# A change to a kernel

A Trainium2 kernel in Tile. Each change is traced through the code before it is run; then its result is given, and at the end why.

## The inputs

From the reference program:

~~~python
D_MODEL = 1024
BATCH = 1
SEQ = 1024
DEPTH = 1
HEAD_DIM = 64
SWA_Q_HEADS = 8
SWA_KV_HEADS = 2
SWA_GROUP = SWA_Q_HEADS // SWA_KV_HEADS
WINDOW = 128
FOX_HEADS = 4
MLA_HEADS = 4
MLA_Q_RANK = 256
MLA_KV_RANK = 128
MLA_NOPE_DIM = 64
MLA_ROPE_DIM = 32
MLA_V_DIM = 64
ROPE_THETA = 10000.0
REL_BUCKETS = 32
REL_MAX_DIST = 128
D_FF = 2816
CONV_WIDTH = 3
Q_BLOCK = 128
EPS = 1e-6
NEG_INF = -1e30
SWA_WIDTH = SWA_Q_HEADS * HEAD_DIM
FOX_WIDTH = FOX_HEADS * HEAD_DIM
MLA_WIDTH = MLA_HEADS * MLA_V_DIM
MIX_WIDTH = SWA_WIDTH + FOX_WIDTH + MLA_WIDTH
SWA_COLS = (SWA_Q_HEADS + 2 * SWA_KV_HEADS) * HEAD_DIM
FOX_COLS = 3 * FOX_HEADS * HEAD_DIM + FOX_HEADS
MLA_COLS = MLA_Q_RANK + MLA_KV_RANK + MLA_ROPE_DIM
IN_COLS = SWA_COLS + FOX_COLS + MLA_COLS
MLA_QK_DIM = MLA_NOPE_DIM + MLA_ROPE_DIM
kernel_name = "hymba_swa_fox_mla_convffn_trunk"
_drawn_inputs = setup_inputs
def setup_inputs(seed: int = 0) -> dict:
    key = jax.random.key(seed)
    ks = jax.random.split(key, 20)
    L, D = DEPTH, D_MODEL
    f32 = jnp.float32
    def nrm(k, shape, scale):
        return jax.random.normal(k, shape, f32) * scale
    def gain(k, shape):
        return 1.0 + 0.05 * jax.random.normal(k, shape, f32)
    return {
        "x": jax.random.normal(ks[0], (BATCH, SEQ, D), f32),
        "attn_pre_norm": gain(ks[1], (L, D)),
        "w_in": nrm(ks[2], (L, D, IN_COLS), D ** -0.5),
        "forget_bias": 2.0 + 0.5 * jax.random.normal(ks[3], (L, FOX_HEADS), f32),
        "swa_sinks": nrm(ks[4], (L, SWA_Q_HEADS), 0.5),
        "rel_bias": nrm(ks[5], (REL_BUCKETS, SWA_Q_HEADS), 0.5),
        "q_latent_norm": gain(ks[6], (L, MLA_Q_RANK)),
        "w_uq": nrm(ks[7], (L, MLA_Q_RANK, MLA_HEADS * MLA_QK_DIM), MLA_Q_RANK ** -0.5),
        "kv_latent_norm": gain(ks[8], (L, MLA_KV_RANK)),
        "w_ukv": nrm(ks[9], (L, MLA_KV_RANK, MLA_HEADS * (MLA_NOPE_DIM + MLA_V_DIM)), MLA_KV_RANK ** -0.5),
        "group_norm": gain(ks[10], (L, MIX_WIDTH)),
        "w_out": nrm(ks[11], (L, MIX_WIDTH, D), MIX_WIDTH ** -0.5),
        "attn_post_norm": gain(ks[12], (L, D)),
        "ffn_pre_norm": gain(ks[13], (L, D)),
        "w_up": nrm(ks[14], (L, D, 2 * D_FF), D ** -0.5),
        "conv_w": nrm(ks[15], (L, CONV_WIDTH, 2 * D_FF), CONV_WIDTH ** -0.5),
        "conv_b": nrm(ks[16], (L, 2 * D_FF), 0.02),
        "w_down": nrm(ks[17], (L, D_FF, D), D_FF ** -0.5),
        "ffn_post_norm": gain(ks[18], (L, D)),
    }
def setup_inputs(seed=0):
    import zlib
    import numpy as np
    out = dict(_drawn_inputs(seed))
    spreads = {}
    factors = {'swa_sinks': 8.0, 'q_latent_norm': 2.715, 'conv_b': 3.423}
    for name, (base, spread) in spreads.items():
        noise = np.random.default_rng([zlib.crc32(name.encode()), seed]).standard_normal(out[name].shape)
        drawn = base * np.exp(spread * noise) if base else spread * noise
        out[name] = __import__('jax').numpy.asarray(drawn.astype(out[name].dtype))
    for name, factor in factors.items():
        out[name] = (out[name] * factor).astype(out[name].dtype)
    return out
~~~

## The kernel

This version passes the check below.

~~~python
from contextlib import ExitStack
import numpy as np
import concourse.bass as bass
import concourse.tile as tile
from concourse import mybir
from concourse._compat import with_exitstack
F32 = mybir.dt.float32
F32R = mybir.dt.float32r
BF16 = mybir.dt.bfloat16
AF = mybir.ActivationFunctionType
ALU = mybir.AluOpType
AX = mybir.AxisListType
PSUM = bass.MemoryType.PSUM
DRAM = bass.MemoryType.DRAM
P = 128
SEQ = 1024
D = 1024
NT = SEQ // P
NK = D // P
DFF = 2816
NC2 = DFF // P
EPS = 1e-6
NEG = -1e30
RATIO = 1.5
RATIO2 = 1.05
SLOTS = 42
@with_exitstack
def trunk_kernel(ctx: ExitStack, tc: tile.TileContext, a: dict, out: bass.AP):
    nc = tc.nc
    V, A, G, T = nc.vector, nc.scalar, nc.gpsimd, nc.tensor
    cst = ctx.enter_context(tc.tile_pool(name="cst", bufs=1))
    slots = ctx.enter_context(tc.tile_pool(name="slots", bufs=SLOTS))
    small = ctx.enter_context(tc.tile_pool(name="small", bufs=6))
    dram = ctx.enter_context(tc.tile_pool(name="dram", bufs=1, space=DRAM))
    ps2 = ctx.enter_context(tc.tile_pool(name="ps2", bufs=2, space=PSUM))
    ps1 = ctx.enter_context(tc.tile_pool(name="ps1", bufs=2, space=PSUM))
    def S(name, dt=F32, shape=(P, 1024), tag="s", bufs=None):
        return slots.tile(list(shape), dt, tag=tag, name=name, bufs=bufs)
    def sm(name, w, dt=F32):
        return small.tile([P, w], dt, tag=f"sm{w}", name=name)
    def bank(name, tag="mm", shape=(P, 512)):
        return ps1.tile(list(shape), F32, tag=tag, name=name)
    def banks(name, shape=(P, 1024)):
        return ps2.tile(list(shape), F32, tag="sc", name=name)
    def load(dst, src):
        dst = dst.bitcast(F32) if dst.dtype == F32R else dst
        src = src.bitcast(F32) if src.dtype == F32R else src
        nc.sync.dma_start(out=dst, in_=src)
    def const(name, shape, src, dt=F32):
        t = cst.tile(list(shape), dt, name=name)
        load(t, src)
        return t
    def blk(i, n=P):
        return slice(i * n, (i + 1) * n)
    def rstd(dst, ssq, n):
        w = ssq.shape[-1]
        v = sm("var", w)
        V.tensor_scalar(out=v, in0=ssq, scalar1=1.0 / n, scalar2=EPS, op0=ALU.mult, op1=ALU.add)
        G.tensor_tensor(out=dst, in0=v, in1=mhalf[:, 0:w], op=ALU.pow)
    def square_sum(dst, src):
        j = small.tile([P, 1024], BF16, tag="junk", name="junk", bufs=1)
        A.activation(j[:, 0:src.shape[-1]], src, AF.Square, accum_out=dst)
    def copy_hi(dst, src, eng):
        if eng is V:
            V.tensor_copy(dst, src)
        else:
            A.copy(dst, src)
    def sub(dst, x, hi, eng=None):
        (eng or G).tensor_tensor(out=dst, in0=x, in1=hi.bitcast(F32), op=ALU.subtract)
    def mm3(ps, lh, ll, rh, rl, start, stop):
        T.matmul(ps, lhsT=lh, rhs=rh, start=start, stop=False)
        T.matmul(ps, lhsT=lh, rhs=rl, start=False, stop=False)
        T.matmul(ps, lhsT=ll, rhs=rh, start=False, stop=stop)
    KF0, QF0, CKV, CQ, KF1, QF1, KA, VA, QA = 0, 1, 2, 3, 5, 6, 7, 8, 9
    TG = 292
    wkeys = []
    for i in (KF0, QF0):
        wkeys.append((("ct", i), a["wqk"][i], 1024))
    for j in range(4):
        wkeys.append((("tg", j), a["wtg"][j], 2 * TG))
    for i in (KF1, QF1, CKV, CQ, CQ + 1):
        wkeys.append((("ct", i), a["wqk"][i], 1024))
    wkeys.append((("ukv", 0), a["w_ukv"], 512))
    wkeys.append((("uq", 0), a["w_uq"], 1024))
    for i in (KA, VA, QA, QA + 1, QA + 2, QA + 3):
        wkeys.append((("ct", i), a["wqk"][i], 1024))
    for k in (4, 5, 6, 7, 0, 1, 2, 3):
        wkeys.append((("wo", k), a["w_out"][k], 1024))
    wkeys.append((("up", 0), a["w_up"][0], 1024))
    wkeys.append((("up", NC2), a["w_up"][NC2], 1024))
    for g in range(NC2 // 2):
        i = 2 * g + 1
        wkeys.append((("up", i), a["w_up"][i], 1024))
        wkeys.append((("up", NC2 + i), a["w_up"][NC2 + i], 1024))
        if i + 1 < NC2:
            wkeys.append((("up", i + 1), a["w_up"][i + 1], 1024))
        wkeys.append((("dn", i - 1), a["w_down"][i - 1], 1024))
        wkeys.append((("dn", i), a["w_down"][i], 1024))
        if i + 1 < NC2:
            wkeys.append((("up", NC2 + i + 1), a["w_up"][NC2 + i + 1], 1024))
    windex = {k[0]: j for j, k in enumerate(wkeys)}
    wraw, wsp = {}, {}
    wpos = [0, 0]
    def w_ahead(ld, sp):
        while wpos[0] < min(ld, len(wkeys)):
            key, src, n = wkeys[wpos[0]]
            wpos[0] += 1
            wraw[key] = S("wraw")
            load(wraw[key][:, 0:n], src)
        while wpos[1] < min(sp, len(wkeys)):
            key, src, n = wkeys[wpos[1]]
            wpos[1] += 1
            raw = wraw.pop(key)[:, 0:n]
            hi, lo = S("wh", F32R), S("wl", F32R)
            if key[0] == "wo":
                g = g_grp[:, key[1]:key[1] + 1]
                A.activation(hi[:, 0:n], raw, AF.Identity, scale=g)
                V.scalar_tensor_tensor(out=lo[:, 0:n], in0=raw, scalar=g, in1=hi[:, 0:n].bitcast(F32),
                                       op0=ALU.mult, op1=ALU.subtract)
            else:
                copy_hi(hi[:, 0:n], raw, V if key[0] in ("dn", "tg") else A)
                sub(lo[:, 0:n], raw, hi[:, 0:n])
            wsp[key] = (hi, lo)
    def W(key, ld=3, sp=2):
        j = windex[key]
        w_ahead(j + ld, j + sp)
        return wsp[key]
    pp = const("pp", [P, 27], a["pp"])
    g_pre, g_ql, g_kvl, g_grp, g_ffn = (pp[:, 0:8], pp[:, 8:10], pp[:, 10:11], pp[:, 11:19], pp[:, 19:27])
    mhalf = cst.tile([P, 8], F32, name="mhalf")
    V.memset(mhalf, -0.5)
    ones = cst.tile([P, P], F32, name="ones")
    V.memset(ones, 1.0)
    zero = cst.tile([P, P], F32, name="zero")
    V.memset(zero, 0.0)
    rst = cst.tile([P, NT], F32, name="rst")
    den = cst.tile([P, NT, 16], F32, name="den")
    ident = cst.tile([P, P], F32, name="ident")
    hTh = [S(f"hTh{k}", F32R) for k in range(NK)]
    hTl = [S(f"hTl{k}", F32R) for k in range(NK)]
    R = S("R")
    def load_xT(c):
        cs = blk(c, 512)
        for k2 in range(NK // 2):
            raw = S("xTraw", F32, (P, 2, 512))
            load(raw, a["xT"][:, 2 * k2:2 * k2 + 2, cs])
            for kk in range(2):
                k = 2 * k2 + kk
                A.activation(hTh[k][:, cs], raw[:, kk], AF.Identity, scale=g_pre[:, k:k + 1])
                V.scalar_tensor_tensor(out=hTl[k][:, cs], in0=raw[:, kk], scalar=g_pre[:, k:k + 1],
                                       in1=hTh[k][:, cs].bitcast(F32), op0=ALU.mult, op1=ALU.subtract)
    def row_stats(c):
        ssq = sm("ssq4", 4)
        for tt in range(4):
            xt = S("xt")
            load(xt, a["x"][blk(4 * c + tt), :])
            square_sum(ssq[:, tt:tt + 1], xt)
        rstd(rst[:, 4 * c:4 * c + 4], ssq, D)
        A.copy(R[:, blk(c, 512)], along_free(rst[:, 4 * c:4 * c + 4]))
    def along_free(r):
        ps = bank("bps", "tp")
        for tt in range(4):
            dg = small.tile([P, P], F32, tag="dg", name="dg", bufs=2)
            V.tensor_scalar(out=dg, in0=ident, scalar1=r[:, tt:tt + 1], scalar2=None, op0=ALU.mult)
            T.matmul(ps[:, blk(tt)], lhsT=ones, rhs=dg, start=True, stop=True)
        return ps
    def ct_mm(ps, i, c):
        wh, wl = W(("ct", i))
        cs = blk(c, 512)
        for k in range(NK):
            mm3(ps, wh[:, blk(k)], wl[:, blk(k)], hTh[k][:, cs], hTl[k][:, cs], k == 0, k == NK - 1)
    ctmp = {}
    def ct_evac(ps, i, c):
        if c == 0:
            ctmp[i] = S(f"ct{i}")
        V.tensor_tensor(out=ctmp[i][:, blk(c, 512)], in0=ps, in1=R[:, blk(c, 512)], op=ALU.mult)
        if c == 1 and i not in (VA, CKV, CQ, CQ + 1):
            load(cd[i], ctmp[i])
    cd = dram.tile([13, P, SEQ], F32, name="cd")
    vfd = dram.tile([NT, P, 256], F32, name="vfd")
    mvd = dram.tile([NT, P, 256], F32, name="mvd")
    mqd = dram.tile([4, P, SEQ], F32, name="mqd")
    mkd = dram.tile([2, P, SEQ], F32, name="mkd")
    krd = dram.tile([64, SEQ], F32, name="krd")
    fqd = dram.tile([4, 4, SEQ], F32, name="fqd")
    fkd = dram.tile([4, 4, SEQ], F32, name="fkd")
    bd = dram.tile([8, 384], F32, name="bd")
    x2d = dram.tile([SEQ, D], F32, name="x2d")
    w_ahead(1, 1)
    load_xT(0)
    load(ident, a["ident"])
    w_ahead(6, 6)
    pk, pq = banks("pk"), banks("pq")
    ct_mm(pk[:, 0:512], KF0, 0)
    row_stats(0)
    ct_mm(pq[:, 0:512], QF0, 0)
    ct_evac(pk[:, 0:512], KF0, 0)
    ct_evac(pq[:, 0:512], QF0, 0)
    vecs = cst.tile([P, 12], F32, name="vecs")
    load(vecs, a["vecs"].broadcast_to([P, 12]))
    fb, sink = vecs[:, 0:4], vecs[:, 4:12]
    load_xT(1)
    one_r = S("one_r")
    V.memset(one_r[0:8, :], 1.0)
    load(fqd[2:4].rearrange("j h c -> (j h) c"), one_r[0:8, :])
    load(fkd[0:2].rearrange("j h c -> (j h) c"), one_r[0:8, :])
    def tg_mm(ps, t):
        w = [W(("tg", j), 1, 1) for j in range(4)]
        for k in range(NK):
            wh, wl = w[k // 2]
            cs = blk(k % 2, TG)
            mm3(ps[:, 0:TG], hTh[k][:, blk(t)], hTl[k][:, blk(t)], wh[:, cs], wl[:, cs], k == 0, k == NK - 1)
    Z = cst.tile([P, 4, NT], F32, name="Z")
    kr = S("kr", F32, (P, NT, 32))
    def tg1(t):
        ps = bank("pstg")
        tg_mm(ps, t)
        vt = S("vt")
        A.mul(vt[:, 0:TG], ps[:, 0:TG], rst[:, t:t + 1])
        G.tensor_copy(kr[:, t, :], vt[:, 260:292])
        V.tensor_tensor(out=Z[:, :, t], in0=vt[:, 256:260], in1=fb, op=ALU.add)
        load(vfd[t], vt[:, 0:256])
    for t in range(4):
        tg1(t)
    row_stats(1)
    ct_mm(pk[:, 512:1024], KF0, 1)
    ct_mm(pq[:, 512:1024], QF0, 1)
    ct_evac(pk[:, 512:1024], KF0, 1)
    ct_evac(pq[:, 512:1024], QF0, 1)
    for t in range(4, NT):
        tg1(t)
    identb = const("identb", [P, P], a["identb"], BF16)
    maskb = const("maskb", [P, P], a["maskb"], BF16)
    nsink = cst.tile([P, 8], F32, name="nsink")
    V.tensor_scalar(out=nsink, in0=sink, scalar1=-1.0, scalar2=None, op0=ALU.mult)
    def forget():
        triu = S("triu")
        load(triu[:, 0:P], a["triu"])
        z = Z.rearrange("p h t -> p (h t)")
        e = sm("fe", 32)
        V.scalar_tensor_tensor(out=e, in0=z, scalar=-1.0, in1=z, op0=ALU.mult, op1=ALU.min)
        A.activation(e, e, AF.Exp)
        A.activation(e, e, AF.Ln, bias=ones[:, 0:1])
        lf = sm("flf", 32)
        V.scalar_tensor_tensor(out=lf, in0=z, scalar=0.0, in1=e, op0=ALU.min, op1=ALU.subtract)
        pf = sm("fpf", 32)
        lf3 = lf.rearrange("p (h t) -> p h t", t=NT)
        pf3 = pf.rearrange("p (h t) -> p h t", t=NT)
        V.memset(pf, 0.0)
        for t in range(1, NT):
            V.tensor_tensor(out=pf3[:, :, t], in0=pf3[:, :, t - 1], in1=lf3[:, :, t - 1], op=ALU.add)
        ps = bank("fps", "tp")
        T.matmul(ps[0:32, 0:P], lhsT=lf, rhs=triu[:, 0:P], start=True, stop=False)
        T.matmul(ps[0:32, 0:P], lhsT=pf, rhs=ones, start=False, stop=True)
        fr = S("fr", F32R, (P, 4, P))
        A.mul(fr[0:32, 0], ps[0:32, 0:P], 8.0)
        V.scalar_tensor_tensor(out=fr[0:32, 1], in0=ps[0:32, 0:P], scalar=8.0, in1=fr[0:32, 0].bitcast(F32),
                               op0=ALU.mult, op1=ALU.subtract)
        for j in range(2):
            V.tensor_scalar(out=fr[0:32, 2 + j], in0=fr[0:32, j].bitcast(F32), scalar1=-1.0, scalar2=None, op0=ALU.mult)
            load(fqd[j].rearrange("h (t c) -> (h t) c", c=P), fr[0:32, j])
            load(fkd[2 + j].rearrange("h (t c) -> (h t) c", c=P), fr[0:32, 2 + j])
    forget()
    def rope_k():
        cs = S("ropecs")
        load(cs[:, 0:512], a["ropetok"])
        cos = cs[:, 0:256].rearrange("p (t j) -> p t j", t=NT)[:, :, 0:16]
        sin = cs[:, 256:512].rearrange("p (t j) -> p t j", t=NT)[:, :, 0:16]
        d = S("krdup", F32, (P, NT, P))
        tmp = S("krt")
        t1, t2 = kr[:, :, 0:16], kr[:, :, 16:32]
        u = [tmp[:, blk(j)].rearrange("p (t j) -> p t j", t=NT) for j in range(4)]
        for o_, x_, y_ in ((u[0], t1, cos), (u[1], t2, sin), (u[2], t1, sin), (u[3], t2, cos)):
            V.tensor_tensor(out=o_, in0=x_, in1=y_, op=ALU.mult)
        for b in (0, 32):
            V.tensor_tensor(out=d[:, :, b:b + 16], in0=u[0], in1=u[1], op=ALU.subtract)
            V.tensor_tensor(out=d[:, :, b + 16:b + 32], in0=u[2], in1=u[3], op=ALU.add)
        kt = S("krT")
        for c in range(2):
            tp = bank("tpk", "tp")
            for tt in range(4):
                T.transpose(tp[0:64, blk(tt)], d[:, 4 * c + tt, 0:64], ident)
            A.copy(kt[0:64, blk(c, 512)], tp[0:64])
        load(krd, kt[0:64, :])
    lat = {}
    def mla_lat(js, n, c):
        cs = blk(c, 512)
        if c == 0:
            for j in js:
                lat[j] = (S("lath", F32R), S("latl", F32R))
        ps = bank("psl", "tp")
        sq = [S("lsq", F32, (P, 2, 512)) for j in js]
        for x, j in enumerate(js):
            A.activation(sq[x][:, 0], ctmp[j][:, cs], AF.Square)
            T.matmul(ps, lhsT=ones, rhs=sq[x][:, 0], start=x == 0, stop=x == len(js) - 1)
        d = S("ld", F32, (P, 4, P))
        V.tensor_tensor(out=d, in0=ps.rearrange("p (t c) -> p t c", c=P),
                        in1=ident.rearrange("p (o c) -> p o c", o=1).broadcast_to([P, 4, P]), op=ALU.mult)
        q, r = sm("lq", 4), sm("lr", 4)
        V.tensor_reduce(out=q, in_=d, axis=AX.X, op=ALU.add)
        rstd(r, q, n)
        rb = along_free(r)
        for x, j in enumerate(js):
            g = g_kvl if j == CKV else g_ql[:, j - CQ:j - CQ + 1]
            m = sq[x][:, 1]
            V.scalar_tensor_tensor(out=m, in0=ctmp[j][:, cs], scalar=g, in1=rb, op0=ALU.mult, op1=ALU.mult)
            A.copy(lat[j][0][:, cs], m)
            sub(lat[j][1][:, cs], m, lat[j][0][:, cs])
        if c == 1 and len(js) == 2:
            lat["tab"] = S("tab")
            load(lat["tab"], a["tab"])
    def mla_k(h2):
        wh, wl = W(("ukv", 0))
        kt = S("mkt")
        for c in range(2):
            ps = bank("psmk")
            mm3(ps, wh[:, blk(h2)], wl[:, blk(h2)], lat[CKV][0][:, blk(c, 512)], lat[CKV][1][:, blk(c, 512)], True, True)
            copy_hi(kt[:, blk(c, 512)], ps, A)
        load(mkd[h2], kt)
    def mla_v(t2):
        wh, wl = W(("ukv", 0))
        ps = bank("psmv")
        for j in range(2):
            t = 2 * t2 + j
            mm3(ps[:, blk(j, 256)], lat[CKV][0][:, blk(t)], lat[CKV][1][:, blk(t)], wh[:, 256:512], wl[:, 256:512], True, True)
        vt = S("mvt", F32, (P, 2, 256))
        copy_hi(vt[:, :, :].rearrange("p j c -> p (j c)"), ps, V)
        load(mvd[2 * t2:2 * t2 + 2].rearrange("j p c -> p j c"), vt)
    def mla_q(h):
        wh, wl = W(("uq", 0))
        qt = S("mqt")
        for c in range(2):
            ps = bank("psmq")
            for j in range(2):
                ws = slice(j * 512 + h * P, j * 512 + (h + 1) * P)
                mm3(ps, wh[:, ws], wl[:, ws], lat[CQ + j][0][:, blk(c, 512)], lat[CQ + j][1][:, blk(c, 512)], j == 0, j == 1)
            V.tensor_tensor(out=qt[:, blk(c, 512)], in0=ps, in1=lat["tab"][:, blk(c, 512)], op=ALU.mult)
        load(mqd[h], qt)
    def dup(src, name):
        t = S(name)
        load(t[0:64, :], src)
        load(t[64:128, :], src)
        return t
    heads = {}
    vals = {}
    def values(key, h, src):
        if h % 2 == 0:
            vr = S("vr", F32, (P, NT, P))
            load(vr, src[:, :, 64 * h:64 * h + 128].rearrange("t p c -> p t c"))
            for e in range(2):
                v = S("v", F32R, (P, NT, P))
                es = blk(e, 64)
                A.copy(v[:, :, 0:64], vr[:, :, es])
                sub(v[:, :, 64:128], vr[:, :, es], v[:, :, 0:64])
                vals[key, h + e] = v
        return vals[key, h]
    def fox_prep(h):
        rows = blk(h % 2, 64)
        raw = dup(cd[(KF0, KF1)[h // 2], rows, :], "fkr")
        kk, kl = S("fk", F32R), S("fkl", F32R)
        copy_hi(kk, raw, A)
        sub(kl[0:64, :], raw[0:64, :], kk[0:64, :])
        load(kl[64:68, :], fkd[:, h, :])
        raw = dup(cd[(QF0, QF1)[h // 2], rows, :], "fqr")
        q2, qf = S("fq", F32R), S("fqf", F32R)
        copy_hi(q2, raw, V)
        load(qf[0:64, :], q2[0:64, :])
        load(qf[64:68, :], fqd[:, h, :])
        sub(q2[64:128, :], raw[64:128, :], q2[64:128, :])
        heads["f", h] = dict(passes=[(q2, 128, kk), (qf, 68, kl)], v=values("f", h, vfd), scale=0.125,
                             k=h // 2, e=h % 2, d=8 + h)
    def mla_prep(h):
        raw = S("mkr")
        load(raw[0:64, :], mkd[h // 2, blk(h % 2, 64), :])
        load(raw[64:128, :], krd)
        kh, kl = S("mkh", F32R), S("mkl", F32R)
        copy_hi(kh, raw, A)
        sub(kl, raw, kh)
        raw = S("mqr")
        load(raw, mqd[h])
        qh, ql = S("mqh", F32R), S("mql", F32R)
        copy_hi(qh, raw, V)
        sub(ql, raw, qh)
        heads["m", h] = dict(passes=[(qh, 128, kh), (ql, 128, kh), (qh, 128, kl)], v=values("m", h, mvd),
                             scale=96.0 ** -0.5, k=2 + h // 2, e=h % 2, d=12 + h)
    oBC = {}
    def pt_evac(tp):
        pt = S("pt", F32R, (P, 2, 512), tag="pt", bufs=2)
        A.copy(pt[:, 0], tp)
        sub(pt[:, 1], tp, pt[:, 0], V)
        return pt
    def add_halves(dst, src, e):
        es, xs = blk(e, 64), blk(1 - e, 64)
        t = small.tile([P, 256], F32, tag="ot", name="ot", bufs=3)
        tv = t if len(src.shape) == 2 else t.rearrange("p (a b) -> p a b", b=P)
        A.copy(tv[es], src[xs])
        V.tensor_tensor(out=dst[es], in0=src[es], in1=tv[es], op=ALU.add)
    def dense_A(hd, pr):
        passes, scale = hd["passes"], hd["scale"]
        res = []
        sc = None
        for ii in range(2):
            i = 2 * pr + ii
            n = (i + 1) * P
            off = 0
            if n > 512 or ii == 0:
                sc = banks("scd")
            if n <= 512:
                off = 512 * ii
            elif n == 640:
                off = 128
            c0 = 0
            while c0 < n:
                c1 = min(n, (off + c0) // 512 * 512 + 512 - off)
                for x, (ql, rows, kl) in enumerate(passes):
                    T.matmul(sc[:, off + c0:off + c1], lhsT=ql[0:rows, blk(i)], rhs=kl[0:rows, c0:c1],
                             start=x == 0, stop=x == len(passes) - 1)
                    if c1 == n and x == 0:
                        T.matmul(sc[:, off + n - P:off + n], lhsT=identb, rhs=maskb, start=False, stop=False)
                c0 = c1
            s = sc[:, off:off + n]
            mx, nm = sm("mx", 1), sm("nm", 1)
            V.tensor_reduce(out=mx, in_=s, axis=AX.X, op=ALU.max)
            V.tensor_scalar(out=nm, in0=mx, scalar1=-scale, scalar2=None, op0=ALU.mult)
            p = S("pd", tag="p", bufs=4)
            A.activation(p[:, 0:n], s, AF.Exp, bias=nm, scale=scale, accum_out=den[:, i, hd["d"]:hd["d"] + 1])
            res.append(p)
        return res
    def dense_B(hd, pr, pp_):
        acc = bank("accd")
        for jp in range(pr + 1):
            tp = bank("tpd", "tp")
            for jj in range(2):
                j = 2 * jp + jj
                for ii in range(2):
                    src = zero if j > 2 * pr + ii else pp_[ii][:, blk(j)]
                    T.transpose(tp[:, blk(2 * jj + ii)], src, ident)
            pt = pt_evac(tp)
            for jj in range(2):
                j = 2 * jp + jj
                for x in range(2):
                    T.matmul(acc[:, 0:256], lhsT=hd["v"][:, j], rhs=pt[:, x, blk(jj, 256)],
                             start=j == 0 and x == 0, stop=j == 2 * pr + 1 and x == 1)
        if pr not in oBC:
            oBC[pr] = S(f"oBC{pr}", F32, (P, 4, 256))
        add_halves(oBC[pr][:, hd["k"]], acc[:, 0:256], hd["e"])
    bias = [None, None]
    def bias_line():
        rb = sm("rb", 8)
        load(rb[0:32], a["rel_bias"])
        ol = S("oh")
        load(ol[0:32, 0:384], a["ohl"])
        ml = S("ml")
        load(ml[0:8, 0:384], a["mline"])
        ps = bank("bps", "tp")
        T.matmul(ps[0:8, 0:384], lhsT=rb[0:32], rhs=ol[0:32, 0:384], start=True, stop=True)
        V.tensor_tensor(out=ml[0:8, 0:384], in0=ps[0:8, 0:384], in1=ml[0:8, 0:384], op=ALU.add)
        load(bd, ml[0:8, 0:384])
    def make_bias():
        jr = S("jr")
        load(jr[:, 0:128], a["antid"])
        base = bd[0:1, 0:1]
        for g in range(2):
            br = S("br", F32, (P, 4, 256))
            for h in range(4):
                src = bass.AP(tensor=base.tensor, offset=base.offset + (4 * g + h) * 384, ap=[[1, P], [1, 256]])
                load(br[:, h], src)
            b = S(f"bias{g}")
            for hf in range(2):
                bp = bank("bps2", "tp")
                T.matmul(bp, lhsT=jr[:, 0:128], rhs=br[:, 2 * hf:2 * hf + 2], start=True, stop=True)
                A.copy(b[:, blk(hf, 512)], bp)
            bias[g] = b.rearrange("p (h k) -> p h k", h=4)
    va = []
    def swa_values():
        va.extend(S(f"va{g}", F32R, (P, NT, P)) for g in range(2))
        for c in range(2):
            tp = bank("tpv", "tp", (P, 4, P))
            for tt in range(4):
                T.transpose(tp[:, tt], ctmp[VA][:, blk(4 * c + tt)], ident)
            for g in range(2):
                ts_ = blk(c, 4)
                src = tp[:, :, blk(g, 64)]
                A.copy(va[g][:, ts_, 0:64], src)
                sub(va[g][:, ts_, 64:128], src, va[g][:, ts_, 0:64], V)
    swk = []
    def swa_keys():
        kl = S("skl", F32R)
        for g in range(2):
            raw = dup(cd[KA, blk(g, 64), :], "skr")
            kk = S("sk", F32R)
            copy_hi(kk, raw, A)
            sub(kl[blk(g, 64), :], raw[blk(g, 64), :], kk[blk(g, 64), :])
            swk.append((kk, kl))
    swq = {}
    def swa_q(n):
        raw = S("sqr", F32, (P, 8, P))
        src = cd[QA:QA + 4].rearrange("j (e r) c -> r (j e) c", e=2)[:, :, blk(n)]
        load(raw[0:64], src)
        load(raw[64:128], src)
        q = S("sq", F32R, (P, 8, P))
        copy_hi(q, raw, V)
        for g in range(2):
            rows, cols = blk(1 - g, 64), blk(g, 4)
            sub(q[rows, cols], raw[rows, cols], q[rows, cols])
        swq[n] = q
    def swa_A(n, g):
        kk, kl = swk[g]
        q = swq[n]
        sc = banks("scs", (P, 4, 256))
        k0 = 0 if n else 128
        ks = slice((n - 1) * P + k0, (n + 1) * P)
        for h in range(4):
            T.matmul(sc[:, h, k0:], lhsT=q[:, 4 * g + h], rhs=kk[:, ks], start=True, stop=False)
            T.matmul(sc[:, h, k0:], lhsT=q[blk(g, 64), 4 * g + h], rhs=kl[blk(g, 64), ks], start=False, stop=True)
        p = S("ps", F32, (P, 4, 256), tag="p", bufs=4)
        V.scalar_tensor_tensor(out=p[:, :, k0:], in0=sc[:, :, k0:], scalar=0.125, in1=bias[g][:, :, k0:],
                               op0=ALU.mult, op1=ALU.add)
        mx, nm, es = sm("mx4", 4), sm("nm4", 4), sm("es4", 4)
        gs = blk(g, 4)
        V.tensor_reduce(out=mx, in_=p[:, :, k0:], axis=AX.X, op=ALU.max)
        V.scalar_tensor_tensor(out=nm, in0=mx, scalar=-1.0, in1=nsink[:, gs], op0=ALU.mult, op1=ALU.min)
        V.tensor_tensor(out=es, in0=sink[:, gs], in1=nm, op=ALU.add)
        A.activation(es, es, AF.Exp)
        for h in range(4):
            A.activation(p[:, h, k0:], p[:, h, k0:], AF.Exp, bias=nm[:, h:h + 1],
                         accum_out=den[:, n, 4 * g + h:4 * g + h + 1])
        V.tensor_tensor(out=den[:, n, gs], in0=den[:, n, gs], in1=es, op=ALU.add)
        return p
    def swa_B(n, g, p, oA):
        acc = bank("accs", "mm", (P, 4, P))
        ws = (0, 1) if n else (1,)
        for w in ws:
            tp = bank("tps", "tp")
            for h in range(4):
                T.transpose(tp[:, blk(h)], p[:, h, blk(w)], ident)
            pt = pt_evac(tp)
            for x in range(2):
                T.matmul(acc, lhsT=va[g][:, n - 1 + w], rhs=pt[:, x], start=w == ws[0] and x == 0, stop=w == 1 and x == 1)
        for e in range(2):
            add_halves(oA[:, blk(g, 2)], acc[:, e::2], e)
    tokT = {}
    def mixed1(t, part, oA=None):
        on = S("on", F32, (P, 512))
        hs = blk(part, 8)
        rd = sm("rden", 8)
        V.reciprocal(rd, den[:, t, hs])
        tp = bank("tpo", "tp")
        for j in range(4):
            T.transpose(tp[:, blk(j)], oA[:, j] if part == 0 else oBC[t // 2][:, j, blk(t % 2)], ident)
        V.tensor_tensor(out=on.rearrange("p (h c) -> p h c", c=64), in0=tp.rearrange("p (h c) -> p h c", c=64),
                        in1=rd.rearrange("p (h o) -> p h o", o=1).broadcast_to([P, 8, 64]), op=ALU.mult)
        gs = (slice(0, 512),) if part == 0 else (slice(0, 256), slice(256, 512))
        sq, r = sm("gsq", len(gs)), sm("gr", len(gs))
        for j, g in enumerate(gs):
            square_sum(sq[:, j:j + 1], on[:, g])
        rstd(r, sq, 512 // len(gs))
        for j, g in enumerate(gs):
            V.tensor_scalar(out=on[:, g], in0=on[:, g], scalar1=r[:, j:j + 1], scalar2=None, op0=ALU.mult)
        tokT[t, part] = on
    def mixed2(t, part):
        on = tokT[t, part]
        o = S("ohl", F32R, (P, 2, 4, P))
        tp = bank("tpo2", "tp")
        for j in range(4):
            T.transpose(tp[:, blk(j)], on[:, blk(j)], ident)
        copy_hi(o[:, 0], tp, A)
        sub(o[:, 1], tp, o[:, 0], V)
        tokT[t, part] = o
    zt, h2z = {}, {}
    def out_proj(t, part):
        o = tokT[t, part]
        wo = [W(("wo", (4 + k) % 8), 1, 1) for k in range(NK)]
        wo = wo[4:] if part == 0 else wo[:4]
        if part == 1:
            zt[t] = S("z")
        z = zt[t]
        for hf in range(2):
            hs = blk(hf, 512)
            ps = bank("pso")
            for k in range(4):
                mm3(ps, o[:, 0, k], o[:, 1, k], wo[k][0][:, hs], wo[k][1][:, hs], k == 0, k == 3)
            if part == 1:
                copy_hi(z[:, hs], ps, A)
            else:
                V.tensor_tensor(out=z[:, hs], in0=ps, in1=z[:, hs], op=ALU.add)
    def post(t):
        z = zt.pop(t)
        xt = S("xr")
        load(xt, a["x"][blk(t), :])
        sq, r = sm("zsq", 1), sm("zr", 1)
        square_sum(sq, z)
        rstd(r, sq, D)
        V.scalar_tensor_tensor(out=z, in0=z, scalar=r, in1=gpost, op0=ALU.mult, op1=ALU.mult)
        (V if t >= NT - 2 else G).tensor_tensor(out=z, in0=z, in1=xt, op=ALU.add)
        load(x2d[blk(t), :], z)
        sq2, r2 = sm("zsq", 1), sm("zr", 1)
        square_sum(sq2, z)
        rstd(r2, sq2, D)
        V.tensor_scalar(out=z, in0=z, scalar1=r2, scalar2=None, op0=ALU.mult)
        h2z[t] = z
    h2h, h2l = {}, {}
    def h2_T(c):
        for k2 in range(NK // 2):
            hi, lo = S("h2h", F32R, (P, 2, 512)), S("h2l", F32R, (P, 2, 512))
            h2h[c, k2], h2l[c, k2] = hi, lo
            for kk in range(2):
                k = 2 * k2 + kk
                tp = bank("tph", "tp")
                for tt in range(4):
                    T.transpose(tp[:, blk(tt)], h2z[4 * c + tt][:, blk(k)], ident)
                g = g_ffn[:, k:k + 1]
                A.activation(hi[:, kk], tp, AF.Identity, scale=g)
                V.scalar_tensor_tensor(out=lo[:, kk], in0=tp, scalar=g, in1=hi[:, kk].bitcast(F32),
                                       op0=ALU.mult, op1=ALU.subtract)
    psu = {}
    def up_mm(i, c):
        wh, wl = W(("up", i))
        if c == 0:
            psu[i] = banks("psu")
        for k in range(NK):
            mm3(psu[i][:, blk(c, 512)], wh[:, blk(k)], wl[:, blk(k)], h2h[c, k // 2][:, k % 2], h2l[c, k // 2][:, k % 2],
                k == 0, k == NK - 1)
    fill = []
    def fill_ct(i):
        def f(c):
            ps = bank("psct")
            ct_mm(ps, i, c)
            ct_evac(ps, i, c)
        return [(5.2, step(f, 0)), (5.2, step(f, 1))]
    def step(f, *x):
        return lambda: f(*x)
    for i in (KF1, QF1):
        fill += fill_ct(i)
    n_fox = len(fill)
    fill += fill_ct(CKV) + fill_ct(CQ) + [(0.9, step(mla_lat, (CKV,), 128, 0)), (0.9, step(mla_lat, (CKV,), 128, 1))]
    fill += fill_ct(CQ + 1) + [(1.3, step(mla_k, 0)), (1.3, step(mla_k, 1))]
    fill += [(0.7, step(mla_v, t)) for t in range(4)] + [(1.7, step(mla_lat, (CQ, CQ + 1), 256, 0)), (1.7, step(mla_lat, (CQ, CQ + 1), 256, 1))]
    fill += [(0.9, rope_k)]
    fill += [(2.6, step(mla_q, h)) for h in range(4)]
    n_lat = len(fill)
    for i in (KA, VA):
        fill += fill_ct(i)
    fill += [(0.9, swa_values)]
    for i in range(4):
        fill += fill_ct(QA + i)
    fill += [(0.1, bias_line)]
    pos = [0]
    def run_fill(upto=None, cost=None):
        while pos[0] < len(fill) and (upto is None or pos[0] < upto):
            if cost is not None and cost[0] <= 0:
                break
            c, f = fill[pos[0]]
            pos[0] += 1
            f()
            if cost is not None:
                cost[0] -= c
    units = []
    for key, prep in (("f", fox_prep), ("m", mla_prep)):
        for h in range(4):
            units.append((prep, h, (0 if h < 2 else n_fox) if key == "f" else n_lat))
            for pr in range(4):
                units.append((key, h, pr))
    todo = [u for u in units if callable(u[0])]
    units = [u for u in units if not callable(u[0])]
    def prep_next():
        if todo:
            f, h, n = todo.pop(0)
            run_fill(upto=n)
            f(h)
    pend = [None]
    budget = [0.0]
    def unit(key, h, pr):
        p = dense_A(heads[key, h], pr)
        if pend[0] is not None:
            dense_B(*pend[0])
        pend[0] = (heads[key, h], pr, p)
    prep_next()
    run_fill(upto=2)
    last = units[-4:]
    for key, h, pr in units[:-4]:
        if pr == 1:
            prep_next()
        unit(key, h, pr)
        budget[0] += (RATIO if key == "f" else RATIO2) * (1.2 + 1.3 * pr)
        if budget[0] > 0:
            run_fill(cost=budget)
    run_fill()
    swa_keys()
    make_bias()
    swa_q(0)
    gpost = S("gpost")
    load(gpost, a["post"][0:1, :].broadcast_to([P, D]))
    P_, oA = {}, {}
    for n in range(NT + 2):
        if n + 1 < NT:
            swa_q(n + 1)
        for u in last[2 * n:2 * n + 2]:
            unit(*u)
        if n == 2:
            dense_B(*pend[0])
        if n < NT:
            for g in range(2):
                P_[n, g] = swa_A(n, g)
        if n >= 2:
            mixed1(n - 2, 0, oA.pop(n - 2))
        if 1 <= n <= NT:
            oA[n - 1] = small.tile([P, 4, P], F32, tag="oA", name="oA", bufs=2)
            swa_B(n - 1, 0, P_.pop((n - 1, 0)), oA[n - 1])
        if 1 <= n <= NT:
            mixed1(n - 1, 1)
        if n >= 2:
            out_proj(n - 2, 1)
        if 1 <= n <= NT:
            swa_B(n - 1, 1, P_.pop((n - 1, 1)), oA[n - 1])
        if n == NT + 1:
            up_mm(0, 0)
        if n >= 2:
            mixed2(n - 2, 0)
        if 1 <= n <= NT:
            mixed2(n - 1, 1)
        if n >= 2:
            out_proj(n - 2, 0)
        if n >= 3:
            post(n - 3)
        if n == NT:
            h2_T(0)
    up_mm(NC2, 0)
    post(NT - 1)
    h2_T(1)
    cw = const("cw", [P, 2 * NC2, 4], a["cw"])
    yacc = {}
    gu = {}
    def up_tile(i, c0=0):
        for c in range(c0, 2):
            up_mm(i, c)
        ps = psu.pop(i)
        u = S("u")
        w = cw[:, i]
        A.activation(u, ps, AF.Identity, bias=w[:, 3:4], scale=w[:, 2:3])
        V.scalar_tensor_tensor(out=u[:, 1:], in0=ps[:, 0:1023], scalar=w[:, 1:2], in1=u[:, 1:], op0=ALU.mult, op1=ALU.add)
        V.scalar_tensor_tensor(out=u[:, 2:], in0=ps[:, 0:1022], scalar=w[:, 0:1], in1=u[:, 2:], op0=ALU.mult, op1=ALU.add)
        if i < NC2:
            A.activation(u, u, AF.Gelu_apprx_tanh)
            gu[i] = u
        else:
            gt = gu[i - NC2]
            V.tensor_tensor(out=u, in0=gt, in1=u, op=ALU.mult)
            hi, lo = S("guh", F32R), S("gul", F32R)
            A.copy(hi, u)
            sub(lo, u, hi)
            gu[i - NC2] = (hi, lo)
    def down(grp, first, final):
        w = [W(("dn", i)) for i in grp]
        if final:
            gff = S("gff")
            load(gff, a["post"][1:2, :].broadcast_to([P, D]))
        for t in range(NT):
            for hf in range(2):
                hs = blk(hf, 512)
                ps = bank("psd", "mm" if hf else "tp")
                for x, i in enumerate(grp):
                    mm3(ps, gu[i][0][:, blk(t)], gu[i][1][:, blk(t)], w[x][0][:, hs], w[x][1][:, hs],
                        x == 0, x == len(grp) - 1)
                if first:
                    if hf == 0:
                        yacc[t] = S(f"y{t}")
                    A.copy(yacc[t][:, hs], ps)
                else:
                    V.tensor_tensor(out=yacc[t][:, hs], in0=ps, in1=yacc[t][:, hs], op=ALU.add)
            if final:
                y = yacc[t]
                xt = S("x2r")
                load(xt, x2d[blk(t), :])
                sq, r = sm("zsq", 1), sm("zr", 1)
                square_sum(sq, y)
                rstd(r, sq, D)
                V.scalar_tensor_tensor(out=y, in0=y, scalar=r, in1=gff, op0=ALU.mult, op1=ALU.mult)
                V.tensor_tensor(out=y, in0=y, in1=xt, op=ALU.add)
                load(out[0, blk(t), :], y)
    ng = NC2 // 2
    up_tile(0, 1)
    up_tile(NC2, 1)
    for g in range(ng):
        i = 2 * g + 1
        up_tile(i)
        up_tile(NC2 + i)
        if i + 1 < NC2:
            up_tile(i + 1)
        down([i - 1, i], g == 0, g == ng - 1)
        if i + 1 < NC2:
            up_tile(NC2 + i + 1)
def constants():
    c = {}
    c["ident"] = np.eye(P, dtype=np.float32)
    c["antid"] = np.ascontiguousarray(np.eye(P, dtype=np.float32)[::-1])
    c["triu"] = np.triu(np.ones((P, P), np.float32))
    import ml_dtypes
    c["identb"] = np.eye(P, dtype=np.float32).astype(ml_dtypes.bfloat16)
    c["maskb"] = np.where(np.arange(P)[None, :] > np.arange(P)[:, None], NEG, 0.0).astype(ml_dtypes.bfloat16)
    u = np.arange(384)
    dist = 255 - u
    d = np.maximum(dist, 0)
    ratio = np.log(np.maximum(d, 1).astype(np.float32) / np.float32(16)) / np.float32(np.log(128 / 16))
    large = np.minimum(16 + (ratio.astype(np.float32) * np.float32(16)).astype(np.int32), 31)
    bucket = np.where(d < 16, d, large)
    ok = (dist >= 0) & (dist < 128)
    ohl = np.zeros((32, 384), np.float32)
    ohl[bucket[ok], u[ok]] = 1.0
    c["ohl"] = ohl
    c["mline"] = np.ascontiguousarray(np.broadcast_to(np.where(ok, 0.0, NEG).astype(np.float32), (8, 384)))
    inv = np.power(np.float32(10000.0), -(np.arange(16, dtype=np.float32) * np.float32(2.0) / np.float32(32)))
    ang = np.arange(SEQ, dtype=np.float32)[:, None] * inv[None, :].astype(np.float32)
    cos, sin = np.cos(ang).astype(np.float32), np.sin(ang).astype(np.float32)
    tab = np.ones((P, SEQ), np.float32)
    tab[64:80] = cos.T
    tab[80:96] = cos.T
    tab[96:112] = -sin.T
    tab[112:128] = sin.T
    c["tab"] = tab
    tok = np.zeros((P, 2, NT, 32), np.float32)
    tok[:, 0, :, 0:16] = cos.reshape(NT, P, 16).transpose(1, 0, 2)
    tok[:, 1, :, 0:16] = sin.reshape(NT, P, 16).transpose(1, 0, 2)
    c["ropetok"] = tok.reshape(P, 512)
    return c
def layouts(i):
    f = {n: np.asarray(v) for n, v in i.items()}
    x = f["x"][0]
    r = {"x": x, "xT": x.T.reshape(NK, P, SEQ).transpose(1, 0, 2)}
    w = f["w_in"][0]
    def ptile(cols):
        return w[:, cols].reshape(NK, P, -1).transpose(1, 0, 2)
    starts = [1024, 768, 1796, 1540, 1668, 1152, 896, 512, 640, 0, 128, 256, 384]
    r["wqk"] = np.stack([ptile(slice(s, s + P)).reshape(P, NK * P) for s in starts])
    tg = np.concatenate([np.arange(1280, 1540), np.arange(1924, 1956)])
    r["wtg"] = ptile(tg).reshape(P, 4, 2 * 292).transpose(1, 0, 2)
    uq = f["w_uq"][0].reshape(2, P, 4, 96)
    uq = np.concatenate([uq, uq[..., 80:96], uq[..., 64:80]], axis=-1)
    r["w_uq"] = uq.transpose(1, 0, 2, 3).reshape(P, 1024)
    ukv = f["w_ukv"][0].reshape(P, 4, 2, 64)
    r["w_ukv"] = ukv.transpose(0, 2, 1, 3).reshape(P, 512)
    r["w_out"] = f["w_out"][0].reshape(NK, P, D)
    r["w_up"] = f["w_up"][0].reshape(NK, P, 2 * NC2, P).transpose(2, 1, 0, 3).reshape(2 * NC2, P, 1024)
    r["w_down"] = f["w_down"][0].reshape(NC2, P, D)
    cw = np.concatenate([f["conv_w"][0], f["conv_b"]], axis=0)
    r["cw"] = cw.reshape(4, 2 * NC2, P).transpose(2, 1, 0)
    r["pp"] = np.concatenate([f[n][0].reshape(-1, P).T for n in
                              ("attn_pre_norm", "q_latent_norm", "kv_latent_norm", "group_norm", "ffn_pre_norm")], axis=1)
    r["vecs"] = np.concatenate([f["forget_bias"], f["swa_sinks"]], axis=1)
    r["rel_bias"] = f["rel_bias"]
    r["post"] = np.concatenate([f["attn_post_norm"], f["ffn_post_norm"]], axis=0)
    r.update(constants())
    return {n: np.ascontiguousarray(v) for n, v in r.items()}
def kernel(**inputs):
    import concourse.bacc as _bacc
    from concourse.bass_utils import run_bass_kernel_spmd as _run
    nc = _bacc.Bacc("TRN2", target_bir_lowering=False, num_devices=1)
    arrays, aps = {}, {}
    for name, v in layouts(inputs).items():
        arrays[f"in_{name}_dram"] = v
        aps[name] = nc.dram_tensor(f"in_{name}_dram", v.shape, mybir.dt.from_np(v.dtype), kind="ExternalInput").ap()
    out = nc.dram_tensor("out_0_dram", (1, SEQ, D), F32, kind="ExternalOutput").ap()
    with tile.TileContext(nc, schedule_with_timeline_sim=True) as tc:
        trunk_kernel(tc, aps, out)
    r = _run(nc, [arrays], core_ids=[0])
    return r.results[0]["out_0_dram"]
~~~

## The check

Each version is built for the chip and then run in the instruction-level simulator with its race detector on. The run must end, and the outputs must be finite and agree with the reference within bounds. A version can fail by a data race, a semaphore race, a deadlock, NaN or inf, wrong values, a read of memory that it has not written, or a refusal by the build. The simulator fills memory that was never written with NaN and refuses most reads of bytes that still belong to an earlier tile. Tile gives a tile its slot at its first write; tiles of one tag take their slots in the order in which the code first writes them, while other ready work may be reordered; a deadlock over slots is found when the kernel is built.

## Change 1, to the kernel above

~~~diff
--- before.py
+++ after.py
@@ -23,7 +23,7 @@
 NEG = -1e30
 RATIO = 1.5
 RATIO2 = 1.05
-SLOTS = 42
+SLOTS = 38
 @with_exitstack
 def trunk_kernel(ctx: ExitStack, tc: tile.TileContext, a: dict, out: bass.AP):
     nc = tc.nc
@@ -105,7 +105,7 @@
         while wpos[0] < min(ld, len(wkeys)):
             key, src, n = wkeys[wpos[0]]
             wpos[0] += 1
-            wraw[key] = S("wraw")
+            wraw[key] = S("wraw", tag="wr", bufs=4)
             load(wraw[key][:, 0:n], src)
         while wpos[1] < min(sp, len(wkeys)):
             key, src, n = wkeys[wpos[1]]
~~~

### Trace

1. Hunk one sets `SLOTS` from 42 to 38, the default buffer count of tag "s" in pool `slots`. Hunk two moves `wraw` from tag "s" to its own tag "wr" with `bufs=4`. No operand, semaphore, bank or index changes.

2. Space: a slot is 1024 fp32, or 4 KiB per partition. Before, 42 + 4 ("p") + 2 ("pt") = 48; after, 38 + 4 + 4 + 2 = 48. No growth.

3. Does "wr" stall with four buffers? `w_ahead(1, 1)` uses key 0, then `w_ahead(6, 6)` loads keys 1 to 5 ahead of their splits. Key 4 takes key 0's slot and key 5 needs key 1's. The split of key 1 needs only `wh` and `wl` of tag "s", not load 5, so it runs and frees the slot. Later `W(key, ld=3, sp=2)` keeps about one raw outstanding. This closes.

4. Tag "s" at the start: hTh/hTl 16, R 1, six split weights 12, two ct tiles, kr 1 make 32, plus vt or xt. That fits in 38.

5. Fill order from the budgets (fox 1.8, 3.75, 5.7, 7.65). Items 0 and 1 run first. Head f0 runs items 2 to 5, ending at -1.9. Head f1: pr0 none; pr1 preps f2 and runs item 6 (CQ c0); pr2 item 7; pr3 items 8, 9, 10, ending at -0.4. Head f2: pr0 item 11; pr1 preps f3, no fill at -0.05; pr2 starts at 5.65 and runs 12 to 18, ending at -1.45; pr3 starts at 6.2 and runs 19 to 22.

6. At item 6: hT/R/kr 18, f1's four operands and v 5, oBC 4, ct CKV 1, f2 with two v tiles 6, weights CQ and CQ+1 4. That is 38, and `ctmp[CQ]` is a 39th. Does it lock? `dense_A` for f1 pr2 and pr3 needs only "sc", "p" and small tiles. `dense_B` of pr1 returns its p tiles, so `dense_A` of pr3 may run ahead and release f1's four operands. This excess resolves.

7. At f3's prep and item 12 the program-order count reaches 41: 34, f3's 4, `uq` weights 2, `mkt` 1. Again `dense_A` of f2 pr3 can run ahead and release f2's four, leaving 37. It resolves by the same route.

8. Item 19, `mla_lat((CQ, CQ + 1), 256, 1)`, lies in f2 pr3, after f2's last `dense_A`. Live: hT 16, R 1, kr 1 = 18; oBC 4 = 22; v2 and v3 = 24; f3's fk, fkl, fq, fqf = 28; `uq` weights, already split by `W(("ukv", 0))`, = 30; ct CQ and CQ+1 = 32; four lat tiles from c=0 = 36. `sq = [S("lsq", F32, (P, 2, 512)) for j in js]` adds 2 = 38. `d = S("ld", F32, (P, 4, P))` needs a 39th slot. The old total here, one raw included, was 40 of 42.

9. Can anything release a slot before `ld` is written? lsq, ct and lat wait on `rb`, which follows `ld` through q, r and `along_free`. kr waits on `rope_k`, whose krt and krdup come later in tag "s". The `uq` weights wait on `mla_q`, which needs the c=1 latents. hT and R wait for KA, VA and QA, whose weights need later slots. oBC lives to `mixed1`.

10. Can v2 go? Its last reader is `dense_B` of f2 pr3, called in unit f3 pr0. Its `tpd` tiles use tag "tp". The next "tp" tile in code order is `bps` of `along_free`, whose matmul reads `dg`, made from `r`, made from `ld`. Tag order keeps `tpd` behind it, so v2 stays.

11. Can f3's four go? They need `dense_A` through f3 pr3. Tag "p" has 4 buffers: f2 pr3 holds two until the blocked `dense_B`, and f3 pr0 takes the other two. f3 pr1 then finds none. v3 needs f3's `dense_B`, also behind `bps`. Unlike steps 6 and 7, no run-ahead is left, and the four "wr" buffers cannot serve tag "s".

12. Weighing: the "wr" queue and the space total are sound, and the excesses in steps 6 and 7 depend on legal reordering. Item 19 is a closed cycle: `ld` waits for a slot, and every one of the 38 holders waits on `ld` or on a tile ordered behind it. It follows from tag order rather than timing, so the forecast is a slot deadlock found at build.

Verdict before the run: it deadlocks (chance of passing: 7 in 100).

### Result

The version deadlocked.

~~~text
DeadlockException: Deadlock detected!
Tile wraw_2527 (needed by I-2528, InstDMACopy from kernel.py::48) is waiting for a slot of tag 'wr' of pool 'slots' (bufs=4); all of that tag's slots are held by wraw_1653, wraw_1887, wraw_2093, wraw_2269.
Tile ld_1832 (needed by I-1833, InstTensorTensor from kernel.py::297) is waiting for a slot of tag 's' of pool 'slots' (bufs=38); all of that tag's slots are held by R_99, ct3_1217, ct4_1450, fk_1552, fkl_1553, fq_1560, fqf_1561, hTh0_83, hTh1_84, hTh2_85, hTh3_86, hTh4_87, hTh5_88, hTh6_89, hTh7_90, hTl0_91, hTl1_92, hTl2_93, hTl3_94, hTl4_95, hTl5_96, hTl6_97, hTl7_98, kr_290, lath_1723, lath_1725, latl_1724, latl_1726, lsq_1826, lsq_1827, oBC0_846, oBC1_926, oBC2_1024, oBC3_1122, v_1145, v_1148, wh_1655, wl_1656.
Tile pd_2065 (needed by I-2066, InstActivation from kernel.py::426) is waiting for a slot of tag 'p' of pool 'slots' (bufs=4); all of that tag's slots are held by pd_1771, pd_1783, pd_1937, pd_1946.
Tile scd_2137 (needed by I-2138, InstMatmult from kernel.py::416) is waiting for a slot of tag 'sc' of pool 'ps2' (bufs=2); all of that tag's slots are held by scd_2057, scd_2125.
If the tiles on a line above must be live at the same time, raise bufs= for their tag or give some of them another tag.
  line 863, in kernel: with tile.TileContext(nc, schedule_with_timeline_sim=True) as tc:
~~~

## Trying a fix

Steps 8 to 11 found this: the message's `ld_1832` lacks a slot of tag "s", and all 38 are held, `lsq_1826`, `lsq_1827`, both `ct` and four latent tiles included. `SLOTS = 38` set it off. `ld` can use the first half of `lsq`, already read into `psl`.

~~~diff
--- before.py
+++ after.py
@@ -294,5 +294,5 @@
             A.activation(sq[x][:, 0], ctmp[j][:, cs], AF.Square)
             T.matmul(ps, lhsT=ones, rhs=sq[x][:, 0], start=x == 0, stop=x == len(js) - 1)
-        d = S("ld", F32, (P, 4, P))
+        d = sq[0][:, 0].rearrange("p (t c) -> p t c", c=P)
         V.tensor_tensor(out=d, in0=ps.rearrange("p (t c) -> p t c", c=P),
                         in1=ident.rearrange("p (o c) -> p o c", o=1).broadcast_to([P, 4, P]), op=ALU.mult)
~~~

Item 19 then peaks at 38 of 38. The squares are dead once `psl` exists, and `m` uses the other half. `rope_k` reaches 37, with `krdup` and `krT` written after `ropecs` can go. QA+1 at head m1 pr2 counts 39 in program order, but `dense_A` of pr3 can run ahead and release m1's four operands. The out projection stays near 37. Space is unchanged. A miscounted later peak is the main risk. Chance of passing: 84 in 100.

The patched version passed the check.

The run confirms that the `mla_lat` call of item 19 fits in 38 slots, that no later peak locks, and that values and races pass; the program was not run on a chip. The patch cures the fault. It adds no order: `d` needs `psl`, whose matmuls have read the squares. Both hunks of the change stay; what goes is the separate buffer for `ld`. The count of 39 at QA+1 was not measured; the pass only fits the run-ahead argued there.

## Why change 1 failed

The rule, from the check's description and the message: a tile needs a free slot of its tag at its first write, and tiles of one tag are first written in code order. An excess in program order locks only when no holder can be released by work that does not stand behind the blocked tile. Before the change, this point needed 40 of the 42 slots of tag "s", `ld` and one raw weight tile included. The change took away four slots but moved only one live tile out, so 39 tiles were left for 38 slots.

On a chip. The build stops while the instructions are being ordered, so no program exists and nothing reaches a chip.

The trace in hindsight. The forecast was right, by the real cause. Steps 8 to 11 decided it: the list of holders agrees with step 8 tile for tile, and step 11's shortage of "p" shows as the line on `pd_2065`. The build got past the excesses of steps 6 and 7, as argued there, since f3's operands already hold slots while f2's are gone. Step 3's single outstanding raw holds in program order; the message shows loads run ahead until all four "wr" buffers are held, with `wraw_2527` waiting, which follows from the block in tag "s". The patched version took away the one excess tile, kept 38 slots and four raw buffers, and passed, so neither number had to go back.

To carry over. When a change moves one kind of tile to its own tag and shrinks the old tag, count at the tightest point how many of the moved tiles are really live there, and compare the remaining live tiles with the new count. Where they exceed it, check whether the holders can be released by work that does not stand behind the blocked tile in another tag's order. If not, raise the count, or look for a temporary that can take the dead part of a tile already held.
